# A change to a kernel

A Trainium2 kernel in Tile. Each change is traced through the code before it is run; then its result is given, and at the end why.

## The inputs

From the reference program:

~~~python
D_MODEL = 1024
BATCH = 1
SEQ = 256
DEPTH = 1
CTX_LEN = 256
GRID_W = 64
N_MIXERS = 2
EPS = 1e-6
N_MOD = 6
HG_EXPAND = 128
HG_HEADS = D_MODEL // HG_EXPAND
HG_DV = D_MODEL // HG_HEADS
HG_CHUNK = 64
N_HG_PROJ = 5
POOL_WINDOWS = (2, 4, 8, 16)
POOL_GROUPS = len(POOL_WINDOWS)
POOL_GDIM = D_MODEL // POOL_GROUPS
N_EXPERTS = 16
N_EXPERT_GROUPS = 4
EXPERTS_PER_GROUP = N_EXPERTS // N_EXPERT_GROUPS
TOP_K = 2
D_EXPERT = 256
DEPTH_2 = 4
CHUNK = 64
N_MIXERS_2 = 3
N_RET = (DEPTH_2 + 2) // 3
N_CONV = (DEPTH_2 + 1) // 3
N_SB = DEPTH_2 // 3
RET_HEADS = 4
RET_DK = D_MODEL // RET_HEADS
RET_DV = 2 * D_MODEL // RET_HEADS
ROPE_BASE = 10000.0
CONV_WIDTH = 31
SB_HEADS = 16
SB_DH = D_MODEL // SB_HEADS
SB_BLOCK = 128
D_FF = 4 * D_MODEL
_drawn_inputs = setup_inputs
def setup_inputs(seed=0):
    out = dict(first_inputs(seed))
    for name, value in second_inputs(seed + 1).items():
        if name != "x":
            out[name + "_2"] = value
    return out
def setup_inputs(seed=0):
    import zlib
    import numpy as np
    out = dict(_drawn_inputs(seed))
    spreads = {}
    factors = {'ctx': 3.501,
     'c_ctx': 4.236,
     'hg_lb_fwd': 2.786,
     'hg_lb_bwd': 2.729,
     'ret_q_norm_2': 3.88,
     'ret_k_norm_2': 3.925,
     'ret_gn_w_2': 4.004,
     'ret_gn_b_2': 7.964,
     'conv_pw1_b_2': 8.0,
     'conv_dw_b_2': 5.817,
     'conv_ln_w_2': 5.491,
     'conv_ln_b_2': 8.0,
     'conv_pw2_b_2': 7.091,
     'sb_q_norm_2': 8.0,
     'sb_k_norm_2': 26.847,
     'final_norm_2': 8.208}
    for name, (base, spread) in spreads.items():
        noise = np.random.default_rng([zlib.crc32(name.encode()), seed]).standard_normal(out[name].shape)
        drawn = base * np.exp(spread * noise) if base else spread * noise
        out[name] = __import__('jax').numpy.asarray(drawn.astype(out[name].dtype))
    for name, factor in factors.items():
        out[name] = (out[name] * factor).astype(out[name].dtype)
    return out
~~~

## The kernel

This version passes the check below. Parts that the changes do not touch are left out, as marked.

~~~python
import math
from contextlib import ExitStack, nullcontext
import numpy as np
import concourse.bass as bass
from concourse import mybir
from concourse.masks import make_identity
F32 = mybir.dt.float32
F32R = mybir.dt.float32r
BF16 = mybir.dt.bfloat16
I32 = mybir.dt.int32
AF = mybir.ActivationFunctionType
OP = mybir.AluOpType
AX = mybir.AxisListType
D = 1024
T = 256
EPS = 1e-6
NEXP = 16
# ... lines 18 to 23 stand in the diff
    def __init__(self, tc, a, ctx, dump=None):
# ... lines 25 to 35 stand in the diff
        self.n = 0
        self.traced = 0
        self.loaded = 0
        self.used = 0
        self.raw = {}
        self.spl = {}
        self.nchunks = a["w"].shape[0]
# ... lines 43 to 45 left out
    def t8(self, shape, dt=F32):
        return self.p8.tile(shape, dt, tag="t8", name=self.nm("t8"))
    def t4(self, shape, dt=F32):
        return self.p4.tile(shape, dt, tag="t4", name=self.nm("t4"))
    def t2(self, shape, dt=F32):
        return self.p2.tile(shape, dt, tag="t2", name=self.nm("t2"))
    def tiny(self, shape, dt=F32):
        return self.pt.tile(shape, dt, tag="tiny", name=self.nm("tiny"))
    def psum(self, shape):
# ... lines 55 to 67 stand in the diff
        lo = self.wp.tile([128, 1024], F32R, tag="lo", name=f"wlo_{i}")
        self.nc.scalar.activation(hi, r, AF.Copy)
        self.nc.vector.tensor_sub(lo, r, hi.bitcast(F32))
# ... lines 71 to 77 stand in the diff
        return [t.rearrange("p (k c) -> p k c", c=cols) for t in c]
    def mm_a(self, out, w, x, ks=range(8)):
        nc = self.nc
        wh, wl = w
        for i, (ww, j) in enumerate(((wh, 0), (wl, 0), (wh, 1))):
            for k in ks:
                nc.tensor.matmul(out, ww[:, k], x[j][:, k], start=(i == 0 and k == 0), stop=(i == 2 and k == 7))
    def mm_b(self, out, w, x, tok, k0, nk, first, last):
        nc = self.nc
        wh, wl = w
        for i, (ww, j) in enumerate(((wh, 0), (wl, 0), (wh, 1))):
            for k in range(nk):
                nc.tensor.matmul(out, x[j][:, k0 + k, tok], ww[:, k], start=(first and i == 0 and k == 0),
                                 stop=(last and i == 2 and k == nk - 1))
    def tok(self, tt):
        return slice(tt * 128, (tt + 1) * 128)
# ... lines 94 to 99 left out
    def step(self):
        for g in list(self.side):
            if next(g, StopIteration) is StopIteration:
                self.side.remove(g)
    def flush(self):
        while self.side:
            self.step()
# ... lines 107 to 112 left out
    def proj_tok(self, xs, evac, pt=None):
# ... lines 114 to 120 left out
    def proj_feat(self, x):
        p = self.psum([128, 2, 256])
        for mt in range(2):
            self.mm_a(p[:, mt], self.chunk(128), x)
        return p
    def new_acc(self):
        return [[self.psum([128, 512]) for _ in range(2)] for _ in range(2)]
    def out_chunks(self, srcs, acc, first=True, last=True, hold=0, done=None, step=(), tmajor=False):
        n = len(srcs)
        ws = []
        for c in range(n):
            ws.append(self.chunk(1024))
            if c < n - hold:
                for tt in range(2):
                    for half in range(2):
                        self.out_mm(acc, ws[c], srcs[c], tt, half, first and c == 0, last and c == n - 1)
            if c in step:
                self.step()
        order = [(tt, half) for tt in range(2) for half in range(2)]
        for tt, half in order if tmajor else sorted(order, key=lambda o: o[1]):
            for c in range(n - hold, n):
                self.out_mm(acc, ws[c], srcs[c], tt, half, first and c == 0, last and c == n - 1)
            if done is not None:
                with self.tc.high_priority(400):
                    done(tt, half)
# ... lines 146 to 148 left out
    def hilo(self, src, shape=None, hi=None, lo=None):
        hi_ = hi if hi is not None else self.t8(shape, F32R)
        lo_ = lo if lo is not None else self.t8(shape, F32R)
        self.nc.scalar.activation(hi_, src, AF.Copy)
        self.nc.vector.tensor_sub(lo_, src, hi_.bitcast(F32))
        return hi_, lo_
    def consts(self):
        nc, a, cp = self.nc, self.a, self.cp
        def c(name, shape, dt=F32):
            return cp.tile(shape, dt, tag=name, name=name)
        self.ident = c("ident", [128, 128])
# ... lines 160 to 163 left out
        nc.vector.memset(self.epsc, EPS)
        self.ones_q = c("ones_q", [128, 128])
        nc.vector.memset(self.ones_q, 1.0 / 256)
        self.ones_d = c("ones_d", [128, 128])
        nc.vector.memset(self.ones_d, 1.0 / 1024)
# ... lines 169 to 185 stand in the diff
    def bcast_row(self, i):
        t = self.t4([128, 1024])
        self.nc.gpsimd.dma_start(t, self.a["rows"][i:i + 1].partition_broadcast(128).rearrange("p a d -> p (a d)"))
        return t
    def rpow(self, e):
        r = self.tiny([128, e.shape[1]])
        self.nc.gpsimd.tensor_tensor(r, e, self.mhalf[:, :e.shape[1]], op=OP.pow)
        return r
# ... lines 194 to 202 stand in the diff
        e = self.tiny([128, 1])
        nc.vector.tensor_scalar(e, ms[:, 0:1], ms[:, 1:2], EPS, op0=OP.add, op1=OP.add)
        return e
    def norm_rstd(self, src):
        return self.rpow(self.mean_sq(src))
    def transposes(self, src, k0, n=4):
        pt = self.psum([128, n, 128])
        for k in range(n):
            self.nc.tensor.transpose(pt[:, k], src[:, (k0 + k) * 128:(k0 + k + 1) * 128], self.ident)
        return pt
    def mods(self):
        g = self.mods_gen()
        while True:
            try:
                next(g)
            except StopIteration as e:
                return e.value
# ... lines 220 to 246 left out
        pt = self.psum([128, 4, 2])
# ... lines 248 to 253 left out
    def mod_bcast(self, r, dst, brow, h):
        nc = self.nc
        s = slice(h * 512, (h + 1) * 512)
        if h == 0:
            nc.gpsimd.dma_start(dst, self.a["rows"][brow:brow + 1].partition_broadcast(128).rearrange("p a d -> p (a d)"))
        p = self.psum([128, 512])
        nc.tensor.matmul(p, self.sel4, r, start=True, stop=True)
        nc.vector.tensor_add(dst[:, s], p, dst[:, s])
    def later(self, fn, lag=1):
        def g():
            for _ in range(lag):
                yield
            fn()
        self.side.append(g())
    def first_mods(self):
        nc, cp = self.nc, self.cp
        cc = self.cc
        sg = self.tiny([128, 8, 2])
# ... lines 272 to 277 left out
    def norm_t(self, src_tile):
        nc = self.nc
        xt = self.t8([128, 8, 256])
        for tt in range(2):
            s = src_tile[:, tt]
            xs = self.t4([128, 1024])
            r = self.norm_rstd(s)
            nc.vector.tensor_scalar(xs, s, r[:, 0:1], None, op0=OP.mult)
            for h in range(2):
                pt = self.transposes(xs, 4 * h)
                nc.scalar.activation(xt[:, 4 * h:4 * h + 4, self.tok(tt)], pt, AF.Copy)
        return xt
    def modulate(self, xt, A, B, i, hl, half):
        nc = self.nc
        hi, lo = hl
# ... lines 293 to 297 left out
    def block_one(self):
        nc, cp = self.nc, self.cp
        self.first_mods()
        B1 = cp.tile([128, 8, 2], F32, tag="B1", name="B1")
        A1 = cp.tile([128, 8, 2], F32, tag="A1", name="A1")
        bm = self.col("bmod")
        ctx = self.t8([128, 2, 1024])
        nc.sync.dma_start(ctx, self.a["ctx"].rearrange("(t p) d -> p t d", p=128))
# ... lines 306 to 312 stand in the diff
        hc, hl = ([self.t8([128, 8, 256], F32R) for _ in range(2)] for _ in range(2))
        pt = [self.psum([128, 512]) for _ in range(4)]
        for h in range(2):
            r = self.mods()
            self.mod_cols(r, B1, bm[:, 0:8], h)
# ... lines 318 to 336 left out
    def hgrn(self, hc, hl):
        nc, cp = self.nc, self.cp
        lb = cp.tile([128, 2, 8], F32, tag="lb", name="lb")
        oml = cp.tile([128, 2, 8], F32, tag="oml", name="oml")
        lgt = self.col("lb").rearrange("p (d s h) -> p d s h", d=2, s=2)
        df = self.tiny([128, 2, 8])
# ... lines 343 to 352 stand in the diff
        vl = self.t8([128, 2, 1024])
        for cb in range(2):
            cs = slice(cb * 512, (cb + 1) * 512)
            def ev(i, tt, p):
                if i == 0:
                    nc.scalar.activation(vc[:, tt, cs], p, AF.Copy)
                else:
                    nc.vector.tensor_copy(vl[:, tt, cs], p)
            self.proj_tok([hc, hl], ev, None if cb else self.vpt)
        gs = {}
        def gproj(pr):
# ... lines 364 to 370 stand in the diff
        yl = self.t8([128, 8, 256], F32R)
        self.A2 = cp.tile([128, 8, 2], F32, tag="A2", name="A2")
        self.B2 = cp.tile([128, 8, 2], F32, tag="B2", name="B2")
        g1 = self.t4([128, 1024])
        bm = self.col("bmod")
        def a2(r, h):
            self.mod_cols(r, self.A2, bm[:, 32:40], h)
            self.mod_scale(self.A2, self.col("norm2"), h)
# ... lines 379 to 386 left out
        for pr in range(4):
            if pr:
                gproj(pr - 1)
            self.hgrn_pair(pr, hc, hl, vc, vl, gs, yh, yl, lb, oml, smask, ones)
        assert next(self.modg, None) is None
        r = self.mods()
        self.later(lambda r=r: a2(r, 0))
# ... lines 394 to 430 stand in the diff
        gate = lambda: self.after(self.last_exp) if pr else nullcontext()
        pq = self.proj_feat(hl)
        q = self.t2([128, 2, 256])
        with gate():
            nc.scalar.activation(q, pq, AF.Sigmoid)
# ... lines 436 to 438 left out
        for d in range(2):
            f = self.t4([128, 2, 2, 256])
            kk = self.t4([128, 2, 2, 256])
# ... lines 442 to 459 left out
    def hgrn_prep(self, d, q, f, kk, smask, ones):
# ... lines 461 to 463 left out
        cum = self.t2([128, 2, 256])
        cf = cum.rearrange("p a b -> p (a b)")
        ll = f[:, 1].rearrange("p m t -> p (m t)")
        for i in range(2):
# ... lines 468 to 476 stand in the diff
            nc.vector.memset(kc[:, :, 255:256], 1.0)
        else:
            nc.scalar.activation(kc[:, :, 1:256], R[:, :, 0:255], AF.Exp)
            nc.vector.memset(kc[:, :, 0:1], 1.0)
        nc.gpsimd.tensor_mul(kc, kc, kk[:, 0])
        c3 = cf.rearrange("p (c b) -> p c b", b=64)
# ... lines 483 to 492 left out
        nc.scalar.activation(ak, ak, AF.Exp, scale=-1.0)
# ... lines 494 to 500 left out
        kt = d4.rearrange("p (a c) b -> p a (c b)", a=2)
        nc.vector.tensor_mul(kt, kt, k3)
        return kc, aq, ak, cum, kt, el
    def hgrn_side(self, pr, heads, q, dirs, vc, vl, gs, yh, yl, smask, ones):
# ... lines 505 to 511 left out
        for tt in range(2):
# ... lines 513 to 535 left out
        S = {}
# ... lines 537 to 575 left out
        for tt in range(2):
# ... lines 577 to 583 left out
        nc.scalar.activation(sq, pof, AF.Square, scale=1.0 / math.sqrt(128.0))
        e = self.tiny([128, 4])
        nc.vector.tensor_reduce(e, sq, axis=AX.X, op=OP.add)
        nc.vector.tensor_scalar(e, e, EPS, None, op0=OP.add)
        r = self.rpow(e)
        nc.vector.tensor_mul(sq, pof, r.unsqueeze(2).to_broadcast([128, 4, 128]))
        yield
        pt = self.psum([128, 2, 256])
        for i in range(2):
            for tt in range(2):
# ... lines 594 to 689 stand in the diff
        v.tensor_tensor(w8[:, 3], s4[:, :, 2], s4[:, :, 3], op=OP.min)
        v.tensor_max(w8[:, 4], w8[:, 0], w8[:, 2])
        v.tensor_tensor(w8[:, 5], w8[:, 0], w8[:, 2], op=OP.min)
        v.tensor_max(w8[:, 6], w8[:, 1], w8[:, 3])
        v.tensor_max(w8[:, 6], w8[:, 5], w8[:, 6])
        v.tensor_add(w8[:, 7], w8[:, 4], w8[:, 6])
        g3 = w8[:, 7].rearrange("p (t g) -> p t g", g=4)
        bm = self.tiny([128, 2, 1])
        v.tensor_reduce(bm.rearrange("p t a -> p (t a)"), g3, axis=AX.X, op=OP.max)
        oh = self.tiny([128, 2, 4])
        v.tensor_tensor(oh, g3, bm.to_broadcast([128, 2, 4]), op=OP.is_equal)
        np_ = self.tiny([128, 2, 4])
        v.tensor_scalar(np_, oh, -1.0, 1.0, op0=OP.mult, op1=OP.add)
# ... lines 703 to 709 stand in the diff
            if i < 3:
                v.tensor_tensor(cn[:, i, :, i + 1:4], si.to_broadcast([128, 8, 3 - i]), s4[:, :, i + 1:4], op=OP.is_ge)
            if i > 0:
                v.tensor_tensor(cn[:, i, :, 0:i], si.to_broadcast([128, 8, i]), s4[:, :, 0:i], op=OP.is_gt)
        v.tensor_add(cn[:, 0:2], cn[:, 0:2], cn[:, 2:4])
        v.tensor_add(cn[:, 0], cn[:, 0], cn[:, 1])
# ... lines 716 to 765 stand in the diff
        wB = self.bcast_row(ROW[rowname])
        hn = (self.t8([128, 8, 256], F32R), self.t8([128, 8, 256], F32R))
        en = []
        ms = [self.tiny([128, 2]) for _ in range(2)]
        def done(tt, h):
            xt = self.x[:, tt]
            self.residual(acc, tt, h, scale)
            self.feat(tt, h, wB, hn)
            self.sq_half(xt, ms[tt], h)
            if h == 1:
                e = self.ecol()
                self.nc.vector.tensor_scalar(e, ms[tt][:, 0:1], ms[tt][:, 1:2], EPS, op0=OP.add, op1=OP.add)
                en.append(e)
        return (hn, en), done
    def residual(self, acc, tt, h, scale):
        s = slice(h * 512, (h + 1) * 512)
        xt = self.x[:, tt, s]
# ... lines 783 to 786 left out
    def last(self, acc, rowname, scale):
        nc = self.nc
        wB = self.bcast_row(ROW[rowname])
        def done(tt, h):
            self.residual(acc, tt, h, scale)
            if h == 0:
                return
            xt = self.x[:, tt]
            r = self.norm_rstd(xt)
            for h in range(2):
                s = slice(h * 512, (h + 1) * 512)
                o = self.t2([128, 512])
                nc.vector.scalar_tensor_tensor(o, xt[:, s], r[:, 0:1], wB[:, s], op0=OP.mult, op1=OP.mult)
                nc.sync.dma_start(self.a["out"][tt * 128:(tt + 1) * 128, s], o)
# ... lines 801 to 803 left out
        hn, en = hin
        r2 = []
        for tt in range(2):
# ... lines 807 to 809 left out
        acc = None
        pend = []
# ... lines 812 to 839 left out
        ws = [self.chunk(128) for _ in range(4)]
        for ks in (range(0, 4), range(4, 8)):
# ... lines 842 to 846 left out
        for tt in range(2):
# ... lines 848 to 854 left out
        for tt in range(2):
# ... lines 856 to 877 left out
        A = self.t2([128, 2, 256])
        B = self.t2([128, 2, 256])
# ... lines 880 to 884 left out
        pr = self.psum([128, 256])
# ... lines 886 to 890 left out
        nc.scalar.activation(rs, rs, AF.Exp, scale=-0.5)
# ... lines 892 to 909 left out
        py = [self.psum([128, 512]) for _ in range(2)]
# ... lines 911 to 914 left out
        for tt in range(2):
# ... lines 916 to 936 left out
        hn, en = hin
        rc = self.rcols(en)
        v = [self.t8([128, 2, 1024]) for _ in range(2)]
        for cb in range(4):
# ... lines 941 to 957 left out
        uh = [self.t8([128, 8, 256], F32R) for _ in range(2)]
        ul = [self.t8([128, 8, 256], F32R) for _ in range(2)]
# ... lines 960 to 967 left out
        pend = []
# ... lines 969 to 978 left out
        acc = self.new_acc()
        nxt, done = self.boundary(acc, rowname)
        srcs = [((uh[k // 8], ul[k // 8]), k % 8) for k in range(16)]
        self.out_chunks(srcs, acc, hold=4, done=done)
# ... lines 983 to 998 left out
        hn, en = hin
        rc = self.rcols(en)
# ... lines 1001 to 1033 left out
        pm = self.psum([128, 256])
# ... lines 1035 to 1049 left out
        nc.scalar.activation(rs, rs, AF.Exp, scale=-0.5)
# ... lines 1051 to 1055 left out
        ah = self.t8([128, 8, 256], F32R)
        al = self.t8([128, 8, 256], F32R)
# ... lines 1058 to 1061 left out
        acc = self.new_acc()
        pb = self.bcast_row(ROW["pw2b"])
        for tt in range(2):
            nc.gpsimd.tensor_add(self.x[:, tt], self.x[:, tt], pb)
        nxt, done = self.boundary(acc, rowname)
        self.out_chunks([((ah, al), k) for k in range(8)], acc, hold=4, done=done)
# ... lines 1068 to 1073 left out
        pr = self.psum([128, 2, 256])
# ... lines 1075 to 1078 left out
        nc.scalar.activation(rs, rs, AF.Exp, scale=-0.5)
# ... lines 1080 to 1088 left out
        py = None
# ... lines 1090 to 1123 left out
        self.hilo(py, hi=yh[:, s], lo=yl[:, s])
    def sb(self, hin, rowname):
        nc = self.nc
        hn, en = hin
        rc = self.rcols(en)
        v = self.t8([128, 2, 1024])
        for cb in range(2):
# ... lines 1131 to 1147 left out
        acc = self.new_acc()
        nxt, done = self.boundary(acc, rowname)
        self.out_chunks([((yh, yl), k) for k in range(8)], acc, hold=4, done=done)
        return nxt
    def run(self):
# ... lines 1153 to 1157 left out
        hn = (self.hn, self.en)
        d = self.dump or (lambda *_: None)
        hn = self.retention(hn, 0, "ffn0")
        hn = self.ffn(hn, "mix1")
        d(2, self.x)
        hn = self.conv(hn, "ffn1")
        d(3, self.x)
        hn = self.ffn(hn, "mix2")
        hn = self.sb(hn, "ffn2")
        d(4, self.x)
        hn = self.ffn(hn, "mix3")
        hn = self.retention(hn, 1, "ffn3")
# ... lines 1170 to 1180 left out
def _pack_a(w):
    c = w.shape[1]
    return w.reshape(8, 128, c // 128, 128).transpose(2, 1, 0, 3).reshape(c // 128, 128, 1024)
def _pack_b(w):
    k, c = w.shape
    return w.reshape(k // 256, 2, 128, c // 512, 512).transpose(3, 0, 2, 1, 4).reshape(-1, 128, 1024)
def _pack_o(w):
    return w.reshape(-1, 128, 1024)
def _stream(i):
# ... lines 1190 to 1194 left out
    for p in range(4):
        if p:
            out.append(gq[2 * p - 2:2 * p])
        out.append(q[2 * p:2 * p + 2])
        out += [zf[2 * p:2 * p + 2], zb[2 * p:2 * p + 2]]
    out.append(gq[6:])
# ... lines 1201 to 1210 stand in the diff
        q, k, g = _pack_a(w[:, 0:D]), _pack_a(w[:, D:2 * D]), _pack_a(w[:, 4 * D:])
        for h in range(RH):
            out.extend([q[2 * h:2 * h + 2], k[2 * h:2 * h + 2]])
        out.append(g)
        out.append(_pack_o(i["ret_w_out_2"][j]))
# ... lines 1216 to 1238 left out
    return np.ascontiguousarray(np.concatenate(out, axis=0))
# ... lines 1240 to 1256 left out
    return np.ascontiguousarray(np.concatenate([parts[n] for n in COLS], axis=1))
def _tables():
    f = np.float32
    half = 128
    inv = np.power(f(10000.0), -np.arange(half, dtype=f) / f(half)).astype(f)
    ang = (np.arange(T, dtype=f)[:, None] * inv[None, :]).astype(f)
    trig = np.stack([np.cos(ang).T, np.sin(ang).T], axis=1).astype(f)
    lg = np.log(1.0 - np.exp2(-5.0 - np.arange(RH)))
# ... lines 1265 to 1267 left out
    dec = np.where(vis[None], np.exp(lg[:, None, None] * np.abs(t - s)[None]), 0.0)
    decay = np.concatenate([dec[:, 0:128, :], dec[:, 128:, 128:]], axis=2).transpose(1, 0, 2).astype(f)
    tri = np.zeros((128, 192), np.int32)
    r = np.arange(128)
    for b in range(2):
        tri[64 * b:64 * b + 64, 64 * b:64 * b + 64] = np.triu(np.ones((64, 64)))
# ... lines 1274 to 1287 stand in the diff
    out["wm"] = np.ascontiguousarray(i["w_mod"][0].reshape(2, 4, 128, 12, 512).transpose(3, 0, 2, 1, 4)[[0, 2, 1, 3] + list(range(4, 12))]
                                     .reshape(24, 128, 2048))
    out["colv"] = _cols(i)
    out["x"] = np.ascontiguousarray(i["x"][0])
    out["ctx"] = np.ascontiguousarray(i["ctx"][0])
    out["cc"] = np.ascontiguousarray(np.stack([i["c"][0], i["c_ctx"]]).reshape(2, 8, 128).transpose(2, 1, 0))
# ... lines 1294 to 1319 left out
~~~

## The check

Each version is built for the chip and then run in the instruction-level simulator with its race detector on. The run must end, and the outputs must be finite and agree with the reference within bounds. A version can fail by a data race, a semaphore race, a deadlock, NaN or inf, wrong values, a read of memory that it has not written, or a refusal by the build. The simulator fills memory that was never written with NaN and refuses most reads of bytes that still belong to an earlier tile. Tile gives a tile its slot at its first write; tiles of one tag take their slots in the order in which the code first writes them, while other ready work may be reordered; a deadlock over slots is found when the kernel is built.

## Change 1, to the kernel above

~~~diff
--- before.py
+++ after.py
@@ -18,6 +18,8 @@
 RH = 4
 SBH = 16
 TAPS = 31
+NRAW = 5
+NSPL = 5
 PAD = TAPS - 1
 BIG = 1e30
 class Build:
@@ -25,11 +27,11 @@
         self.tc, self.nc, self.a, self.dump = tc, tc.nc, a, dump
         pool = lambda **k: ctx.enter_context(tc.tile_pool(**k))
         self.cp = pool(name="cp", bufs=1)
-        self.wp = pool(name="wp", bufs=5)
+        self.wp = pool(name="wp", bufs=NSPL)
         self.p8 = pool(name="p8", bufs=9)
         self.p4 = pool(name="p4", bufs=5)
-        self.p2 = pool(name="p2", bufs=16)
-        self.pt = pool(name="pt", bufs=12)
+        self.p2 = pool(name="p2", bufs=12)
+        self.pt = pool(name="pt", bufs=16)
         self.pe = pool(name="pe", bufs=8)
         self.ps = pool(name="ps", bufs=8, space=bass.MemoryType.PSUM)
         self.side = []
@@ -55,13 +57,13 @@
         return self.ps.tile(shape, F32, tag="ps", name=self.nm("ps"))
     def load_chunk(self):
         i = self.loaded
-        r = self.wp.tile([128, 1024], F32, tag="raw", bufs=3, name=f"raw_{i}")
+        r = self.wp.tile([128, 1024], F32, tag="raw", bufs=NRAW, name=f"raw_{i}")
         self.nc.sync.dma_start(r, self.a["w"][i])
         self.raw[i] = r
         self.loaded += 1
     def split_chunk(self):
         i = self.traced
-        while self.loaded <= min(i + 2, self.nchunks - 1):
+        while self.loaded <= min(i + NRAW - 1, self.nchunks - 1):
             self.load_chunk()
         r = self.raw.pop(i)
         hi = self.wp.tile([128, 1024], F32R, tag="hi", name=f"whi_{i}")
@@ -71,7 +73,7 @@
         self.spl[i] = (hi, lo)
         self.traced += 1
     def chunk(self, cols):
-        while self.traced <= min(self.used + 3, self.nchunks - 1):
+        while self.traced <= min(self.used + NSPL - 2, self.nchunks - 1):
             self.split_chunk()
         c = self.spl.pop(self.used)
         self.used += 1
@@ -169,17 +171,25 @@
         self.x = c("x", [128, 2, 1024])
         self.colv = c("colv", [128, a["colv"].shape[1]])
         nc.sync.dma_start(self.colv, a["colv"])
-        self.sel2 = c("sel2", [128, 2])
-        nc.sync.dma_start(self.sel2, a["sel2"])
+        self.sel16 = c("sel16", [128, 16])
+        nc.sync.dma_start(self.sel16, a["sel16"])
+        self.sel2 = self.sel16[:, 0:2]
         self.sel4 = c("sel4", [128, 128])
-        nc.vector.tensor_copy(self.sel4, self.sel2[:, 0:1].to_broadcast([128, 128]))
+        nc.vector.tensor_copy(self.sel4, self.sel16[:, 0:1].to_broadcast([128, 128]))
     def late_consts(self):
         nc, a, cp = self.nc, self.a, self.cp
         for n, shape, dt in (("tri", [128, 192], I32), ("trig", [128, 2, 256], F32), ("negu", [128, 2, 128], F32),
-                             ("blk", [128, 128], F32), ("dmask", [128, 32], F32), ("mbias", [128, 384], F32)):
+                             ("blk", [128, 128], F32), ("dmask", [128, 32], F32), ("mbias", [128, 384], F32), ("sort", [128, 2, 128], F32)):
             t = cp.tile(shape, dt, tag=n, name=n)
             nc.sync.dma_start(t, a[n])
             setattr(self, n, t)
+        self.rw = cp.tile([128, 8, 32], F32, tag="rw", name="rw")
+        nc.gpsimd.memset(self.rw, 0.0)
+        nc.gpsimd.dma_start(self.rw[:, :, 0:16], a["rw"])
+        self.rb = cp.tile([128, 16], F32, tag="rb", name="rb")
+        nc.gpsimd.dma_start(self.rb, a["rb"].partition_broadcast(128).rearrange("p a d -> p (a d)"))
+        self.ones1 = cp.tile([128, 128], F32, tag="ones1", name="ones1")
+        nc.gpsimd.memset(self.ones1, 1.0)
     def col(self, name):
         o, n = COLS[name]
         return self.colv[:, o:o + n]
@@ -194,9 +204,10 @@
     def sq_half(self, src, ms, h):
         junk = self.t2([128, 512])
         self.nc.scalar.activation(junk, src[:, h * 512:(h + 1) * 512], AF.Square, scale=1.0 / 32, accum_out=ms[:, h:h + 1])
-    def mean_sq(self, src, ms=None):
-        nc = self.nc
-        if ms is None:
+    def mean_sq(self, src):
+        nc = self.nc
+        ms = src
+        if src.shape[-1] > 2:
             ms = self.tiny([128, 2])
             for h in range(2):
                 self.sq_half(src, ms, h)
@@ -306,7 +317,7 @@
         nc.sync.dma_start(self.x, self.a["x"].rearrange("(t p) d -> p t d", p=128))
         for _ in range(4):
             self.load_mod()
-        while self.loaded < 3:
+        while self.loaded < NRAW:
             self.load_chunk()
         xc = self.norm_t(ctx)
         xl = self.norm_t(self.x)
@@ -343,10 +354,9 @@
         nc.vector.tensor_sub(df, lgt[:, :, 0], lgt[:, :, 1])
         nc.scalar.activation(lb, df, AF.Sigmoid)
         nc.scalar.activation(oml, df, AF.Sigmoid, scale=-1.0)
-        smask = cp.tile([128, 2, 512], BF16, tag="smask", name="smask")
+        smask = cp.tile([128, 576], BF16, tag="smask", name="smask")
         nc.vector.memset(smask, 1.0)
-        nc.vector.memset(smask[:, 0].rearrange("p (a b) -> p a b", b=64)[:, :, 0:1], 0.0)
-        nc.vector.memset(smask[:, 1].rearrange("p (a b) -> p a b", b=64)[:, :, 63:64], 0.0)
+        nc.vector.memset(smask.rearrange("p (a b) -> p a b", b=64)[:, :, 0:1], 0.0)
         ones = cp.tile([128, 256], BF16, tag="ones", name="ones")
         nc.vector.memset(ones, 1.0)
         vc = self.t8([128, 2, 1024])
@@ -364,7 +374,8 @@
             g = self.t2([128, 2, 256])
             p = self.proj_feat(hl)
             with self.after(self.last_exp):
-                nc.scalar.activation(g, p, AF.Silu)
+                nc.scalar.activation(g, p, AF.Sigmoid)
+            nc.vector.scalar_tensor_tensor(g, p, self.col("gnorm"), g, op0=OP.mult, op1=OP.mult)
             gs[pr] = g
             self.step()
         yh = self.t8([128, 8, 256], F32R)
@@ -394,37 +405,49 @@
         self.step()
         gproj(3)
         r2 = self.mods()
-        self.later(lambda: a2(r2, 1))
+        self.later(lambda: a2(r2, 1), 2)
+        self.step()
+        self.g2 = self.t4([128, 1024])
+        for h in range(2):
+            r = self.mods()
+            self.later(lambda r=r, h=h: self.mod_bcast(r, self.g2, 1, h), 2)
+            self.step()
         self.step()
         acc = self.new_acc()
-        h2h = self.t8([128, 8, 256], F32R)
-        h2l = self.t8([128, 8, 256], F32R)
-        xs = {}
+        uh = self.t8([128, 8, 256], F32R)
+        ul = self.t8([128, 8, 256], F32R)
+        self.xr = []
+        ms = [self.tiny([128, 2]) for _ in range(2)]
         def done(tt, h):
-            xt = self.x[:, tt]
             s = slice(h * 512, (h + 1) * 512)
+            ks = slice(4 * h, 4 * h + 4)
+            xt = self.x[:, tt, s]
             nc.vector.tensor_mul(acc[tt][h], acc[tt][h], g1[:, s])
-            nc.vector.tensor_add(xt[:, s], acc[tt][h], xt[:, s])
-            if h == 0:
-                return
-            r = self.norm_rstd(xt)
-            xs = self.t4([128, 1024])
-            for h in range(2):
-                s = slice(h * 512, (h + 1) * 512)
-                ks = slice(4 * h, 4 * h + 4)
-                nc.vector.tensor_scalar(xs[:, s], xt[:, s], r[:, 0:1], None, op0=OP.mult)
-                pt = self.transposes(xs, 4 * h)
-                hh = self.t2([128, 4, 128])
-                for k in range(4):
-                    kk = 4 * h + k
-                    nc.vector.tensor_scalar(hh[:, k], pt[:, k], self.A2[:, kk, 0:1], self.B2[:, kk, 0:1], op0=OP.mult, op1=OP.add)
-                self.hilo(hh, hi=h2h[:, ks, self.tok(tt)], lo=h2l[:, ks, self.tok(tt)])
+            nc.vector.tensor_add(xt, acc[tt][h], xt)
+            self.hilo(self.transposes(xt, 0), hi=uh[:, ks, self.tok(tt)], lo=ul[:, ks, self.tok(tt)])
+            self.sq_half(self.x[:, tt], ms[tt], h)
+            if h == 1:
+                self.xr.append(self.norm_rstd(ms[tt]))
+        self.router_prep()
         srcs = [((yh, yl), k) for k in range(8)]
         self.out_chunks(srcs[:4], acc, last=False, step=(0, 1, 2, 3))
         self.flush()
         self.out_chunks(srcs[4:], acc, first=False, hold=4, done=done, tmajor=True)
-        self.h2 = (h2h, h2l)
-        self.g2r = [self.mods() for _ in range(2)]
+        self.u = (uh, ul)
+    def router_prep(self):
+        nc, cp = self.nc, self.cp
+        v = nc.vector
+        p = self.psum([128, 1])
+        for k in range(8):
+            o = 32 * (k % 4)
+            nc.tensor.matmul(p[o:o + 32], self.rw[:, k], self.B2[:, k, 0:1], start=(k < 4), stop=(k > 3), tile_position=(0, o))
+        cb = self.t2([128, 128])
+        v.tensor_copy(cb, p.to_broadcast([128, 128]))
+        q = self.psum([128, 16])
+        nc.tensor.matmul(q, cb, self.sel16, start=True, stop=True)
+        self.rc = cp.tile([128, 16], F32, tag="rc", name="rc")
+        v.tensor_copy(self.rc, q)
+        v.tensor_mul(self.rw, self.rw, self.A2[:, :, 0:1].to_broadcast([128, 8, 32]))
     def hgrn_pair(self, pr, hc, hl, vc, vl, gs, yh, yl, lb, oml, smask, ones):
         nc = self.nc
         heads = (2 * pr, 2 * pr + 1)
@@ -468,9 +491,9 @@
             o, z = (R[:, i, ::-1], f[:, 0, i, ::-1]) if d == 0 else (R[:, i], f[:, 0, i])
             nc.vector.tensor_tensor_scan(o, ones, z, 0.0, op0=OP.mult, op1=OP.add)
         if d == 0:
-            nc.vector.tensor_tensor_scan(cf, smask[:, 0], ll, 0.0, op0=OP.mult, op1=OP.add)
+            nc.vector.tensor_tensor_scan(cf, smask[:, 0:512], ll, 0.0, op0=OP.mult, op1=OP.add)
         else:
-            nc.vector.tensor_tensor_scan(cf[:, ::-1], smask[:, 1, ::-1], ll[:, ::-1], 0.0, op0=OP.mult, op1=OP.add)
+            nc.vector.tensor_tensor_scan(cf[:, ::-1], smask[:, 1:513][:, ::-1], ll[:, ::-1], 0.0, op0=OP.mult, op1=OP.add)
         kc = self.t2([128, 2, 256])
         if d == 0:
             nc.scalar.activation(kc[:, :, 0:255], R[:, :, 1:256], AF.Exp)
@@ -594,96 +617,244 @@
                 nc.tensor.transpose(pt[:, i, self.tok(tt)], sq[:, 2 * tt + i], self.ident)
         s = slice(2 * pr, 2 * pr + 2)
         y = self.t2([128, 2, 256])
-        nc.vector.scalar_tensor_tensor(y, pt, self.col("gnorm"), gs[pr], op0=OP.mult, op1=OP.mult)
+        nc.vector.tensor_mul(y, pt, gs[pr])
         self.hilo(y, hi=yh[:, s], lo=yl[:, s])
     def moe(self):
         nc, cp = self.nc, self.cp
         v = nc.vector
-        self.moe_started = False
-        h2 = self.h2
-        rw = self.t4([128, 8, 128])
-        nc.gpsimd.memset(rw, 0.0)
-        nc.gpsimd.dma_start(rw[:, :, 0:16], self.a["rw"])
-        rh = self.t4([128, 8, 128], F32R)
-        rl = self.t4([128, 8, 128], F32R)
-        self.hilo(rw, hi=rh, lo=rl)
+        base = self.used
+        u = self.u
         pl = self.psum([128, 256])
-        n = 0
-        for ww, j in ((rh, 0), (rl, 0), (rh, 1)):
+        for j in range(2):
             for k in range(8):
-                nc.tensor.matmul(pl, ww[:, k], h2[j][:, k], start=(n == 0), stop=(n == 23))
-                n += 1
-        self.side.append(self.moe_router(pl))
-        g2 = self.t4([128, 1024])
+                o = 32 * (k % 4)
+                nc.tensor.matmul(pl[o:o + 32], self.rw[:, k], u[j][:, k].bitcast(F32), start=(j == 0 and k < 4), stop=(j == 1 and k > 3),
+                                 tile_position=(0, o))
+        g2 = self.g2
         self.fgB = self.bcast_row(ROW["final"])
         self.fwB = self.bcast_row(ROW["mix0"])
         nc.gpsimd.tensor_mul(self.fwB, self.fwB, self.fgB)
-        for h in range(2):
-            self.later(lambda h=h: self.mod_bcast(self.g2r[h], g2, 1, h), 2)
+        self.xg = [self.t8([128, 2, 1024], F32R) for _ in range(2)]
+        with self.tc.high_priority(300):
+            wt, oh = self.moe_router(pl)
+        for tt in range(2):
+            xs = self.t4([128, 1024])
+            v.tensor_scalar(xs, self.x[:, tt], self.xr[tt][:, 0:1], None, op0=OP.mult)
+            self.hilo(xs, hi=self.xg[0][:, tt], lo=self.xg[1][:, tt])
+        pr = self.psum([128, 8])
+        oh8 = oh.rearrange("p t g -> p (t g)")
+        nc.tensor.matmul(pr, self.sort[:, 0], oh8, start=True, stop=False)
+        nc.tensor.matmul(pr[:, 4:8], self.ones1, oh[:, 0], start=False, stop=True)
+        pm = cp.tile([128, 8], F32, tag="pm", name="pm")
+        v.scalar_tensor_tensor(pm, pr, 1.0, oh8, op0=OP.add, op1=OP.mult)
+        G = self.t4([128, 8, 128], F32R)
+        v.tensor_tensor(G, self.sort[:, 1].unsqueeze(1).to_broadcast([128, 8, 128]), pm.unsqueeze(2).to_broadcast([128, 8, 128]), op=OP.is_equal)
+        pc = self.psum([128, 4])
+        for tt in range(2):
+            nc.tensor.matmul(pc, self.ones1, oh[:, tt], start=(tt == 0), stop=(tt == 1))
+        xg = self.moe_gather(G)
+        mx = self.tiny([128, 1])
+        v.tensor_reduce(mx, pc, axis=AX.X, op=OP.max)
+        mxi = cp.tile([128, 1], I32, tag="mxi", name="mxi")
+        v.tensor_copy(mxi, mx)
+        most = nc.values_load(mxi[0:1, 0:1], min_val=0, max_val=T)
+        pg = self.psum([128, 16])
+        for g in range(4):
+            for tt in range(2):
+                nc.tensor.matmul(pg[:, 4 * g:4 * g + 4], G[:, 4 * tt + g].bitcast(F32), wt[:, tt, 4 * g:4 * g + 4], start=(tt == 0), stop=(tt == 1))
+        cw = cp.tile([128, 16], F32, tag="cw", name="cw")
+        v.tensor_copy(cw, pg)
+        S = self.t8([128, 4, 256], F32R)
+        def transpose_g():
+            for q in range(2):
+                p = self.psum([128, 2, 256])
+                for g in range(2):
+                    for tt in range(2):
+                        nc.tensor.transpose(p[:, g, self.tok(tt)], G[:, 4 * tt + 2 * q + g].bitcast(F32), self.ident)
+                nc.scalar.activation(S[:, 2 * q:2 * q + 2], p, AF.Copy)
+        tk = None
+        def scatter(b, y, tt, half):
+            s = slice(half * 512, (half + 1) * 512)
+            for j in range(2):
+                nc.tensor.matmul(tk[tt][half], S[:, b, self.tok(tt)], y[j][:, s], start=(b == 0 and j == 0), stop=(b == 3 and j == 1))
+        def split_y(acc, y, half):
+            s = slice(half * 512, (half + 1) * 512)
+            self.hilo(acc[half], hi=y[0][:, s], lo=y[1][:, s])
+        def down(aT, acc, e, halves, ws):
+            for half in halves:
+                s = slice(half * 512, (half + 1) * 512)
+                for kt in range(2):
+                    wh, wl = ws[kt]
+                    for i, (ww, j) in enumerate(((wh, 0), (wl, 0), (wh, 1))):
+                        nc.tensor.matmul(acc[half], aT[j][:, kt], ww[:, 0, s], start=(e % 4 == 0 and kt == 0 and i == 0),
+                                         stop=(e % 4 == 3 and kt == 1 and i == 2))
+        def turn(a):
+            pt = self.psum([128, 2, 128])
+            for k in range(2):
+                nc.tensor.transpose(pt[:, k], a[:, k * 128:(k + 1) * 128], self.ident)
+            aT = (self.t2([128, 2, 128], F32R), self.t2([128, 2, 128], F32R))
+            self.hilo(pt, hi=aT[0], lo=aT[1])
+            return aT
+        a = None
         acc = None
-        pend = []
-        evac = []
-        def flush_evac():
-            while evac:
-                e, sg = evac.pop(0)
-                nc.gpsimd.tensor_mul(sg, sg, self.cB[e // 8][:, e % 8].unsqueeze(1).to_broadcast([128, 2, 256]))
-                ah = self.t2([128, 2, 256], F32R)
-                al = self.t2([128, 2, 256], F32R)
-                self.hilo(sg, hi=ah, lo=al)
-                pend.extend([((ah, al), 0), ((ah, al), 1)])
+        y = None
         for e in range(NEXP):
-            pg = self.proj_feat(h2)
-            self.step()
-            pu = self.proj_feat(h2)
-            sg = self.t2([128, 2, 256])
-            nc.scalar.activation(sg, pg, AF.Silu)
-            v.tensor_mul(sg, pu, sg)
-            self.step()
-            evac.append((e, sg))
-            if e < 2:
-                continue
-            if e == 2:
-                self.flush()
-                acc = self.new_acc()
-            self.out_pend(pend, acc, e, 2)
-            flush_evac()
-        self.out_pend(pend, acc, NEXP, len(pend) - 4)
+            b = e // 4
+            p = self.psum([128, 512])
+            for c in range(4):
+                self.mm_b(p, self.chunk(512), (xg[0][c // 2], xg[1][c // 2]), self.tok(b), 2 * c % 4, 2, c == 0, c == 3)
+                if c == 1 and a is not None:
+                    aT = turn(a)
+            if e == 0:
+                transpose_g()
+            if a is not None:
+                if e % 4 == 1:
+                    acc = [self.psum([128, 512]) for _ in range(2)]
+                down(aT, acc, e - 1, range(2), [self.chunk(1024) for _ in range(2)])
+            sg = self.t2([128, 256])
+            nc.scalar.activation(sg, p[:, 0:256], AF.Silu)
+            a = self.t2([128, 256])
+            v.scalar_tensor_tensor(a, p[:, 256:512], cw[:, e:e + 1], sg, op0=OP.mult, op1=OP.mult)
+            if y is not None:
+                if tk is None:
+                    tk = self.new_acc()
+                for tt in range(2):
+                    for half in range(2):
+                        scatter(b - 1, y, tt, half)
+                y = None
+            if e % 4 == 0 and e:
+                y = (self.t4([128, 1024], F32R), self.t4([128, 1024], F32R))
+                for half in range(2):
+                    split_y(acc, y, half)
+            if e == 0:
+                with self.tc.If(most > 128):
+                    self.moe_rest(base, wt, pm)
+                gf = self.t4([128, 1024])
+                nc.gpsimd.tensor_mul(gf, g2, self.fwB)
+                xf = self.t8([128, 2, 1024])
+                for tt in range(2):
+                    nc.gpsimd.tensor_mul(xf[:, tt], self.x[:, tt], self.fwB)
+        aT = turn(a)
+        ws = [self.chunk(1024) for _ in range(2)]
+        y = (self.t4([128, 1024], F32R), self.t4([128, 1024], F32R))
+        for half in range(2):
+            down(aT, acc, NEXP - 1, [half], ws)
+            split_y(acc, y, half)
         self.hn = (self.t8([128, 8, 256], F32R), self.t8([128, 8, 256], F32R))
         self.en = []
-        def done(tt, h):
+        for half in range(2):
+            for tt in range(2):
+                scatter(3, y, tt, half)
+        for half in range(2):
+            s = slice(half * 512, (half + 1) * 512)
+            for tt in range(2):
+                with self.tc.high_priority(400):
+                    t = self.t2([128, 512])
+                    v.tensor_mul(t, tk[tt][half], gf[:, s])
+                    v.tensor_add(t, t, xf[:, tt, s])
+                    self.feat_t(tt, half, t, self.hn)
+        for half in range(2):
+            s = slice(half * 512, (half + 1) * 512)
+            for tt in range(2):
+                v.tensor_mul(tk[tt][half], tk[tt][half], g2[:, s])
+                v.tensor_add(self.x[:, tt, s], tk[tt][half], self.x[:, tt, s])
+        for tt in range(2):
             xt = self.x[:, tt]
-            s = slice(h * 512, (h + 1) * 512)
-            v.tensor_mul(acc[tt][h], acc[tt][h], g2[:, s])
-            v.tensor_add(xt[:, s], acc[tt][h], xt[:, s])
-            self.feat(tt, h, self.fwB, self.hn)
-            if h == 1:
-                e2 = self.mean_sq(xt)
-                r2 = self.rpow(e2)
-                for h in range(2):
-                    s = slice(h * 512, (h + 1) * 512)
-                    v.scalar_tensor_tensor(xt[:, s], xt[:, s], r2[:, 0:1], self.fgB[:, s], op0=OP.mult, op1=OP.mult)
-                e3 = self.mean_sq(xt)
-                e = self.ecol()
-                v.tensor_mul(e, e2, e3)
-                self.en.append(e)
-        self.out_chunks(pend, acc, first=False, hold=4, done=done)
+            e2 = self.mean_sq(xt)
+            r2 = self.rpow(e2)
+            for h in range(2):
+                s = slice(h * 512, (h + 1) * 512)
+                v.scalar_tensor_tensor(xt[:, s], xt[:, s], r2[:, 0:1], self.fgB[:, s], op0=OP.mult, op1=OP.mult)
+            e3 = self.mean_sq(xt)
+            e = self.ecol()
+            v.tensor_mul(e, e2, e3)
+            self.en.append(e)
+    def moe_gather(self, G):
+        nc = self.nc
+        src = self.xg
+        xg = [[self.t8([128, 4, 512], F32R) for _ in range(2)] for _ in range(2)]
+        Gt = G.rearrange("p (t s) c -> p t (s c)", t=2)
+        for k in range(8):
+            p = self.psum([128, 512])
+            for tt in range(2):
+                for j in range(2):
+                    nc.tensor.matmul(p, src[j][:, tt, k * 128:(k + 1) * 128], Gt[:, tt], start=(tt == 0 and j == 0), stop=(tt == 1 and j == 1))
+            t = self.t2([128, 512])
+            A, B = self.A2[:, k, 0:1], self.B2[:, k, 0:1]
+            if k % 2:
+                nc.vector.tensor_scalar(t, p, A, B, op0=OP.mult, op1=OP.add)
+            else:
+                nc.scalar.activation(t, p, AF.Identity, scale=A, bias=B)
+            self.hilo(t, hi=xg[0][k // 4][:, k % 4], lo=xg[1][k // 4][:, k % 4])
+        return xg
+    def moe_rest(self, base, wt, pm):
+        nc = self.nc
+        v = nc.vector
+        w = self.a["w"]
+        h2 = self.t8([128, 8, 256])
+        ov = self.tiny([128, 2])
+        v.tensor_reduce(ov, pm.rearrange("p (t g) -> p t g", t=2), axis=AX.X, op=OP.max)
+        v.tensor_scalar(ov, ov, 128.5, None, op0=OP.is_gt)
+        acc = self.new_acc()
+        p = [self.psum([128, 512]) for _ in range(2)]
+        pt = self.psum([128, 2, 128])
+        wb = [self.t4([128, 2, 512]) for _ in range(2)]
+        sg = self.t2([128, 256])
+        aT = self.t2([128, 2, 128])
+        cw = self.tiny([128, 1])
+        n = 0
+        for k in range(8):
+            pk = p[k % 2][:, 0:256]
+            for tt in range(2):
+                for j in range(2):
+                    nc.tensor.matmul(pk[:, self.tok(tt)], self.xg[j][:, tt, k * 128:(k + 1) * 128].bitcast(F32), self.ident, start=(j == 0), stop=(j == 1))
+            v.tensor_scalar(h2[:, k], pk, self.A2[:, k, 0:1], self.B2[:, k, 0:1], op0=OP.mult, op1=OP.add)
+        def load(i):
+            nonlocal n
+            t = wb[n % 2]
+            n += 1
+            nc.sync.dma_start(t.rearrange("p k c -> p (k c)"), w[base + i])
+            return t
+        for e in range(NEXP):
+            gu = 4 + 6 * (e - 1) if e else 0
+            for q in range(4):
+                t = load(gu + q)
+                for tt in range(2):
+                    for k in range(2):
+                        nc.tensor.matmul(p[tt], h2[:, 2 * q + k, self.tok(tt)], t[:, k], start=(q == 0 and k == 0), stop=(q == 3 and k == 1))
+            wd = [load((8 + 6 * e if e < NEXP - 1 else 94) + k) for k in range(2)]
+            for tt in range(2):
+                nc.scalar.activation(sg, p[tt][:, 0:256], AF.Silu)
+                v.tensor_mul(cw, wt[:, tt, e:e + 1], ov[:, tt:tt + 1])
+                v.scalar_tensor_tensor(sg, p[tt][:, 256:512], cw[:, 0:1], sg, op0=OP.mult, op1=OP.mult)
+                for k in range(2):
+                    nc.tensor.transpose(pt[:, k], sg[:, k * 128:(k + 1) * 128], self.ident)
+                nc.scalar.activation(aT, pt, AF.Copy)
+                for half in range(2):
+                    for k in range(2):
+                        nc.tensor.matmul(acc[tt][half], aT[:, k], wd[k][:, half], start=(e == 0 and k == 0),
+                                         stop=(e == NEXP - 1 and k == 1))
+        for tt in range(2):
+            for half in range(2):
+                s = slice(half * 512, (half + 1) * 512)
+                v.tensor_mul(acc[tt][half], acc[tt][half], self.g2[:, s])
+                v.tensor_add(self.x[:, tt, s], acc[tt][half], self.x[:, tt, s])
     def moe_router(self, pl):
         nc, cp = self.nc, self.cp
         v = nc.vector
-        lg = self.t2([16, 256])
-        nc.scalar.activation(lg, pl[0:16], AF.Copy)
-        yield
+        lg = self.t2([128, 256])
+        nc.scalar.activation(lg, pl, AF.Copy)
         plt = self.psum([128, 2, 16])
         for tt in range(2):
-            nc.tensor.transpose(plt[:, tt], lg[:, self.tok(tt)], self.ident[0:16, 0:16])
+            nc.tensor.matmul(plt[:, tt], lg[:, self.tok(tt)], self.sel16, start=True, stop=True)
         s = self.tiny([128, 2, 16])
-        nc.scalar.activation(s, plt, AF.Sigmoid)
+        for tt in range(2):
+            v.scalar_tensor_tensor(s[:, tt], plt[:, tt], self.xr[tt][:, 0:1], self.rc, op0=OP.mult, op1=OP.add)
+        nc.scalar.activation(s, s, AF.Sigmoid)
         sel = self.tiny([128, 2, 16])
-        rb = cp.tile([128, 16], F32, tag="rb", name="rb")
-        nc.gpsimd.dma_start(rb, self.a["rb"].partition_broadcast(128).rearrange("p a d -> p (a d)"))
-        v.tensor_add(sel, s, rb.unsqueeze(1).to_broadcast([128, 2, 16]))
+        v.tensor_add(sel, s, self.rb.unsqueeze(1).to_broadcast([128, 2, 16]))
         s4 = sel.rearrange("p t (g j) -> p (t g) j", j=4)
-        w8 = self.tiny([128, 8, 8])
+        w8 = self.t2([128, 8, 8])
         v.tensor_max(w8[:, 0], s4[:, :, 0], s4[:, :, 1])
         v.tensor_tensor(w8[:, 1], s4[:, :, 0], s4[:, :, 1], op=OP.min)
         v.tensor_max(w8[:, 2], s4[:, :, 2], s4[:, :, 3])
@@ -703,7 +874,7 @@
         v.tensor_mul(np_[:, :, 1:2], np_[:, :, 0:1], np_[:, :, 1:2])
         v.tensor_mul(np_[:, :, 2:3], np_[:, :, 1:2], np_[:, :, 2:3])
         v.tensor_mul(oh[:, :, 1:4], oh[:, :, 1:4], np_[:, :, 0:3])
-        cn = self.tiny([128, 4, 8, 4])
+        cn = self.t2([128, 4, 8, 4])
         v.memset(cn, 0.0)
         for i in range(4):
             si = s4[:, :, i:i + 1]
@@ -716,50 +887,24 @@
         mk = self.tiny([128, 8, 4])
         v.tensor_scalar(mk, cn[:, 0], 2.0, None, op0=OP.is_lt)
         v.tensor_mul(mk, mk, oh.rearrange("p t g -> p (t g)").unsqueeze(2).to_broadcast([128, 8, 4]))
-        wt = self.tiny([128, 2, 16])
+        wt = cp.tile([128, 2, 16], F32, tag="wt", name="wt")
         v.tensor_mul(wt, s, mk.rearrange("p (t g) j -> p t (g j)", t=2))
         dn = self.tiny([128, 2])
         v.tensor_reduce(dn, wt, axis=AX.X, op=OP.add)
         rd = self.tiny([128, 2])
         v.reciprocal(rd, dn)
         v.tensor_mul(wt, wt, rd.unsqueeze(2).to_broadcast([128, 2, 16]))
-        c48 = self.tiny([128, 2, 48])
-        v.memset(c48, 0.0)
-        ch = self.tiny([128, 2, 16], F32R)
-        v.tensor_copy(ch, wt)
-        v.tensor_copy(c48[:, :, 0:16], ch.bitcast(F32))
-        v.tensor_sub(c48[:, :, 32:48], wt, ch.bitcast(F32))
-        yield
-        yield
-        pc = self.psum([128, 256])
-        for tt in range(2):
-            nc.tensor.transpose(pc[0:48, self.tok(tt)], c48[:, tt], self.ident)
-        cT = self.t2([48, 256], F32R)
-        nc.scalar.activation(cT, pc[0:48], AF.Copy)
-        yield
-        es = self.t8([48, 16, 128], F32R)
-        v.tensor_copy(es, self.ident[0:48, 0:16].unsqueeze(2).to_broadcast([48, 16, 128]))
-        v.tensor_copy(es[32:48], self.ident[32:48, 32:48].unsqueeze(2).to_broadcast([16, 16, 128]))
-        cB = [self.t8([128, 8, 256]) for _ in range(2)]
-        for q in range(8):
-            p = self.psum([128, 2, 256])
-            for j in range(2):
-                nc.tensor.matmul(p[:, j], es[:, 2 * q + j], cT, start=True, stop=True)
-            nc.scalar.activation(cB[q // 4][:, 2 * (q % 4):2 * (q % 4) + 2], p, AF.Copy)
-        self.cB = cB
-    def out_pend(self, pend, acc, e, n):
-        if pend and n > 0:
-            self.out_chunks(pend[:n], acc, first=not self.moe_started, last=False)
-            self.moe_started = True
-            del pend[:n]
+        return wt, oh
     def ecol(self):
         return self.pe.tile([128, 1], F32, tag="ecol", name=self.nm("ecol"))
     def feat(self, tt, h, wB, hn):
         nc = self.nc
         s = slice(h * 512, (h + 1) * 512)
-        ks = slice(4 * h, 4 * h + 4)
         xs = self.t2([128, 512])
         nc.vector.tensor_mul(xs, self.x[:, tt, s], wB[:, s])
+        self.feat_t(tt, h, xs, hn)
+    def feat_t(self, tt, h, xs, hn):
+        ks = slice(4 * h, 4 * h + 4)
         pt = self.transposes(xs, 0)
         self.hilo(pt, hi=hn[0][:, ks, self.tok(tt)], lo=hn[1][:, ks, self.tok(tt)])
     def boundary(self, acc, rowname, scale=None):
@@ -1201,10 +1346,10 @@
     out.append(_pack_o(i["hg_w_out"][0]))
     g, u, dn = (i[n][0] for n in ("moe_w_gate", "moe_w_up", "moe_w_down"))
     for e in range(NEXP):
-        out += [_pack_a(g[e]), _pack_a(u[e])]
-        if e > 2:
-            out.append(_pack_o(dn[e - 3]))
-    out += [_pack_o(dn[e]) for e in range(NEXP - 3, NEXP)]
+        out.append(_pack_b(np.concatenate([g[e], u[e]], axis=1)))
+        if e:
+            out.append(_pack_o(dn[e - 1]))
+    out.append(_pack_o(dn[NEXP - 1]))
     def ret(j):
         w = i["ret_w_in_2"][j]
         out.append(_pack_b(w[:, 2 * D:4 * D]))
@@ -1274,14 +1419,15 @@
         tri[64 * b:64 * b + 64, 128:192] = np.tril(np.ones((64, 64)))
     tri[0:64, 64:128] = 1
     tri[64:128, 0:64] = 1
-    sel2 = ((r[:, None] % 32 % 2 == np.arange(2)[None, :]) & (r[:, None] % 32 < 2)).astype(f)
+    sel16 = (r[:, None] % 32 == np.arange(16)[None, :]).astype(f)
+    sort = np.stack([(r[:, None] < r[None, :]).astype(f), np.broadcast_to((r + 1).astype(f), (128, 128))], axis=1)
     negu = np.stack([-(r[:, None] >= r[None, :]).astype(f), -np.ones((128, 128), f)], axis=1)
     blk = ((r[:, None] // 64) == (r[None, :] // 64)).astype(f) / f(64)
     mb = np.where(r[:, None] < r[None, :], 0.0, -BIG).astype(f)
     mbias = np.concatenate([mb, np.zeros((128, 128), f), mb], axis=1)
     dmask = ((r[:, None] % 32) == np.arange(32)[None, :]).astype(f)
     c = np.ascontiguousarray
-    return {"dmask": dmask, "trig": c(trig), "decay": c(decay), "tri": tri, "sel2": sel2, "negu": c(negu), "blk": c(blk), "mbias": c(mbias)}
+    return {"dmask": dmask, "trig": c(trig), "decay": c(decay), "tri": tri, "sel16": sel16, "sort": c(sort), "negu": c(negu), "blk": c(blk), "mbias": c(mbias)}
 def _arrays(i):
     out = _tables()
     out["w"] = _stream(i)
~~~

### Trace

1. The hunks in diff order.
- `NRAW`, `NSPL`; "raw" tag 3 to 5 slots; `p2` 16 to 12; `pt` 12 to 16.
- `load_chunk`, `split_chunk`, `chunk`: prefetch distances by constant.
- `consts`, `late_consts`: `sel16` replaces `sel2`; new `sort`, `rw`, `rb`, `ones1`.
- `mean_sq`: recognises a two-column source. `block_one`: initial loads up to `NRAW`.
- `smask`: one row of 576. `gproj`: Silu becomes Sigmoid and a product with `gnorm`.
- `hgrn` tail: `g2` earlier, raw transposes into `uh`/`ul`, `router_prep`.
- `moe`: tokens gathered per group into 128 slots, 16 experts, scatter, `moe_rest` under `If`.
- `moe_router`: column-tiled logits, no `cB`. `feat` split in two. `_stream` and `_tables` follow.

2. Weight pipeline. At split i, `while self.loaded <= min(i + NRAW - 1, ...)` loads through i+4. Raw i to i+4 are five tiles in five slots, and raw i-1 was read by the previous split. `used + NSPL - 2` is used+3, as before. Closed.

3. Stream order. `_pack_b` of a [1024,512] matrix gives 4 chunks; `_pack_o` of [256,1024] gives 2. The order is gu0 (0-3), gu1 (4-7), dn0 (8-9), gu2 (10-13), ending gu15 (88-91), dn14 (92-93), dn15 (94-95). `moe` takes four `chunk(512)`, then two `chunk(1024)` for e-1, and two at the end. In `moe_rest`, `4 + 6 * (e - 1)` gives 4, 10 and 88; `8 + 6 * e` gives 8 and 92; the last is 94. All match. In `mm_b`, `2 * c % 4` gives 0, 2, 0, 2 with `c // 2` choosing the tile, so all eight k are covered.

4. Masks and gates. `sel16[:, 0:2]` is one at r%32 equal to 0 or 1, which equals the old `sel2`. The backward mask `smask[:, 1:513]` is zero at i=63, 127, ..., 511, the old places; the zero at index 512 lies inside 576. The bf16 start is 2 bytes off, and the Trainium skill's SBUF page allows any multiple of the element size. In `gproj`, (p·gnorm)·sigmoid(p) is silu·gnorm, so dropping `gnorm` from `y` agrees.

5. Is `A2` complete when `router_prep` reads it? `later(a2(r2,1), 2)` yields at the step after its creation and at the step in h=0, and runs at the step in h=1. All this precedes `self.router_prep()`. The first `mod_bcast` runs at the following step and the second at a later step or in `flush`, before `moe`. The writer of `B2` stands in left-out lines; shift columns come before scale columns in the modulation order, so nothing printed puts it later.

6. Router algebra. Logits are r·Σ x·A2·rw + Σ B2·rw. `router_prep` reads plain `rw` for `rc`, then scales `rw` in place; Tile orders that write after the read. `memset(self.rw, 0.0)` fills columns 16-31, so all 32 output rows per quadrant are written. For `pl`, k=0..3 start at partitions 0, 32, 64, 96 and k=4..7 accumulate there. The Trainium skill's PSUM page makes the zero region a bank × the quadrants written, so the four starts do not clear each other. The row tile is always 0, so the different-row-tile collision does not arise. `sel16` then sums the quadrants.

7. Ranking. `sort[:,0]` is k<m, so `pr` is an exclusive rank; the second matmul adds the first half's count to columns 4:8 with `start=False`, and those bits were set by the first. `pm` is rank+1 for members and 0 otherwise. `sort[:,1]` is c+1 along the free dim, so nonmembers and ranks above 128 match no slot. `pg` finishes each two-matmul group before the next start in that bank. Empty slots hold `B2`, finite, with `cw` zero. Closed.

8. Overflow path. `ov` tests rank+1 > 128.5, exactly the tokens missing from G, and `most > 128` is when any exist. `h2` rebuilds features by the identity from both halves; each tt finishes j=0,1 before the next start. The result is added to `x` before `xf` is formed, so `hn` sees it. `g2` is read as gate. Consistent.

9. PSUM banks. In `moe_rest`: acc 4, p 2, pt 1, total 7; the e=0 `p` was already read by `a`. In the main loop, from e=6: p 1, pt 1, acc 2, tk 4, total 8. At e=5, `p` is read before `tk` is first written. At e=8 `split_y` frees `acc` before the e=9 `acc`. At the end acc and p are free for `feat_t`. It fits exactly, with no cycle.

10. t4, five slots. `g2`, `fgB`, `fwB` leave two: `xs`, then G, then `wb` twice. G's readers (`pg`, the gather, `transpose_g`) precede the `If`, so `wb` fits. Afterwards `fwB` ends with `xf`; `g2`, `fgB`, `gf` plus two `y` make five. Each `y` made in the loop is scattered one expert later, before the next pair. Closed.

11. t8, nine slots. Source `xg` 2, gathered 4, `S` 1, `h2` 1, total 8. Later gathered 4, `S`, `xf`, `hn` 2, also 8. `uh` and `ul` end with `pl`. Closed.

12. Could the `If`, a discrete unit, wait for something after it? At e=0 the last `chunk` call splits through base+6. Five hi slots hold base+2..base+6 once base and base+1 are consumed, and those matmuls stand before the `If`. Raw base+10 needs raw base+5 split, also before it. No cycle.

13. `p2` at 12. In `moe`, live t2 tiles are few, `t`, `sg`, `a` and two `aT` among them. In the HGRN part, `hgrn_prep` returns several tiles per direction and `hgrn_side` retains some; their allocations are mostly left out, so the peak cannot be formed. `r2` and two gate results now also wait together. The risk is a deadlock over slots; the printed lines do not establish one.

14. Legality. GpSimd's new work (`memset`, DMAs, `tensor_mul` on `x`, `fwB`, `g2`) touches SBUF only. VectorE products take one PSUM input each. F32R operands are produced by converting writes; `rw` with `u.bitcast(F32)` and G bitcast with `wt` are F32 on both sides. `xr` tiles live in "tiny", raised to 16, with about nine router tiles beside them. Space: raw +8 KiB against `p2` -8 KiB, smask -896 bytes, new constants about 2.7 KiB, and the largest printed tiny tile shrinks from 512 bytes; the total cannot be formed.

15. Final accumulation. `down` starts at e%4==0 and stops at 3; `scatter` starts at b=0 and stops at b=3, each bank whole. `t` is tk·gf+xf = (tk·g2+x)·fwB, formed before `tk` is overwritten by `g2`. Correct.

16. Weighing. No printed line gives a fault. The riskiest new access is the register-guarded `moe_rest`, closed by the bank and slot counts and the chunk indices; what stays open is the t2 peak in left-out HGRN lines. The forecast is a pass, with a slot deadlock as the main alternative.

Verdict before the run: it passes the check (chance of passing: 68 in 100).

### Result

The version passed the check.

## Why change 1 passed

A near version deadlocked:

~~~text
DeadlockException: Deadlock detected!
Tile t8_410_3831 (needed by I-3830, BassTileConditionalBlock from kernel.py::732) is waiting for a slot of tag 't8' of pool 'p8' (bufs=9); only 7 of that tag's slots are held (by t8_335_3245, t8_336_3246, t8_354_3315, t8_355_3316, t8_356_3317, t8_357_3318, t8_376_3420), but this control-flow block can't start until as many are free as its body uses.
Tile t4_424_4519 (needed by I-4520, InstTensorTensor from kernel.py::735) is waiting for a slot of tag 't4' of pool 'p4' (bufs=5); all of that tag's slots are held by t4_286_2892, t4_333_3240, t4_334_3242, t4_408_3824, t4_409_3825.
[cut]
~~~

From that version to this one (the hunks that bear on the fault; 4 others are left out):

~~~diff
--- before.py
+++ after.py
@@ -729,5 +727,5 @@
                 for half in range(2):
                     split_y(acc, y, half)
-            if e == 4:
+            if e == 0:
                 with self.tc.If(most > 128):
                     self.moe_rest(base, wt, pm)
@@ -801,5 +799,5 @@
         p = [self.psum([128, 512]) for _ in range(2)]
         pt = self.psum([128, 2, 128])
-        wb = [self.t8([128, 2, 1024]) for _ in range(2)]
+        wb = [self.t4([128, 2, 512]) for _ in range(2)]
         sg = self.t2([128, 256])
         aT = self.t2([128, 2, 128])
@@ -816,14 +814,14 @@
             t = wb[n % 2]
             n += 1
-            nc.sync.dma_start(t, w[base + i:base + i + 2].rearrange("c p f -> p c f"))
+            nc.sync.dma_start(t.rearrange("p k c -> p (k c)"), w[base + i])
             return t
         for e in range(NEXP):
             gu = 4 + 6 * (e - 1) if e else 0
-            for q in range(2):
-                t = load(gu + 2 * q).rearrange("p c (k f) -> p (c k) f", k=2)
+            for q in range(4):
+                t = load(gu + q)
                 for tt in range(2):
-                    for k in range(4):
-                        nc.tensor.matmul(p[tt], h2[:, 4 * q + k, self.tok(tt)], t[:, k], start=(q == 0 and k == 0), stop=(q == 1 and k == 3))
-            t = load(8 + 6 * e if e < NEXP - 1 else 94)
+                    for k in range(2):
+                        nc.tensor.matmul(p[tt], h2[:, 2 * q + k, self.tok(tt)], t[:, k], start=(q == 0 and k == 0), stop=(q == 3 and k == 1))
+            wd = [load((8 + 6 * e if e < NEXP - 1 else 94) + k) for k in range(2)]
             for tt in range(2):
                 nc.scalar.activation(sg, p[tt][:, 0:256], AF.Silu)
@@ -835,5 +833,5 @@
                 for half in range(2):
                     for k in range(2):
-                        nc.tensor.matmul(acc[tt][half], aT[:, k], t[:, k, half * 512:(half + 1) * 512], start=(e == 0 and k == 0),
+                        nc.tensor.matmul(acc[tt][half], aT[:, k], wd[k][:, half], start=(e == 0 and k == 0),
                                          stop=(e == NEXP - 1 and k == 1))
         for tt in range(2):
~~~

The tightest place is the conditional block. The deciding rule is in the message: a control-flow block "can't start until as many are free as its body uses".

When the block starts, seven `t8` slots are held: two source `xg`, four gathered `xg` and `S`. In the near version the message lists seven holders, and the body adds `h2` and two `wb` from `self.t8([128, 2, 1024])`, so it needs three. Only two of nine are free. The tile numbers of these holders fit those same tiles; the source pair is read by the body itself, and gathered `xg` and `S` are used by later experts. The wait cannot end.

Here `wb = [self.t4([128, 2, 512]) for _ in range(2)]` leaves the body one `t8` tile, so eight of nine are used.

The two `t4` slots exist because of `if e == 0:`. At that point `g2`, `fgB` and `fwB` hold three of five, and `G` has its last readers before the block. At `e == 4` the `y` pair would hold the other two. The near version's second wait shows that: `t4_424` finds five holders. It is likely `gf`, waiting behind the stalled block. Moving `wb` without the block would leave none free (not run).

`load` and the `wd` list match the smaller tile.

On a chip. No chip run of this version is shown, and a pass in the simulator leaves that open.

The trace in hindsight. The forecast was right. Step 11 decided it: its count of source `xg` 2, gathered 4 and `S` 1 gives the seven holders in the message, and `h2` makes eight of nine. Step 10 gives the `t4` half: three rows plus two `wb` fill five. Neither step states that the block needs its whole body's slots at once, but both counts meet that rule. Step 9's seven banks for the body also fit in eight. Steps 5, 13 and 14 left matters to unprinted lines: the writer of `B2`, the t2 peak and the space total. The result settles the slot deadlock at 12 `p2` slots, the space total and the value of `B2` for this run in the simulator.

To carry over. When a Tile conditional block is added or moved, count for each tag the tiles live at its start plus the slots its body itself takes, since the block starts only when all the slots for its body are free together; check also which tiles become live between the old and new position.
